# A change to a kernel

A Trainium2 kernel in Tile for eight cores. Each change is traced through the code before it is run; then its result is given, and at the end why.

## The reference

~~~python
import jax, jax.numpy as jnp
from jax import lax
import numpy as np
D_MODEL = 1024
BATCH = 1
SEQ = 1024
DEPTH = 2
LRU_WIDTH = D_MODEL
LRU_HEADS = 8
LRU_HEAD_DIM = LRU_WIDTH // LRU_HEADS
LRU_CONV = 4
LRU_C = 8.0
SC_WIDTH = D_MODEL
SC_HEADS = 8
SC_CONV = 3
POOL_WIDTH = 2 * D_MODEL
POOL_WINDOWS = (2, 4, 8, 16)
POOL_GROUPS = len(POOL_WINDOWS)
POOL_GROUP_DIM = POOL_WIDTH // POOL_GROUPS
EVEN_IN = 2 * LRU_WIDTH + 4 * SC_WIDTH
EVEN_SPLITS = (LRU_WIDTH, 2 * LRU_WIDTH, 2 * LRU_WIDTH + SC_WIDTH,
               2 * LRU_WIDTH + 2 * SC_WIDTH, 2 * LRU_WIDTH + 3 * SC_WIDTH)
N_EVEN = (DEPTH + 1) // 2
N_ODD = DEPTH // 2
EPS = 1e-6
kernel_name = "hybrid_rglru_shortconv_pool_adaln"
def rmsnorm(x, g):
    xf = x.astype(jnp.float32)
    y = xf * lax.rsqrt(jnp.mean(xf * xf, axis=-1, keepdims=True) + EPS)
    return (y * g.astype(jnp.float32)).astype(x.dtype)
def causal_dwconv(x, w, b=None):
    k_width = w.shape[0]
    s = x.shape[1]
    xp = jnp.pad(x, ((0, 0), (k_width - 1, 0), (0, 0)))
    y = xp[:, 0:s] * w[0]
    for k in range(1, k_width):
        y = y + xp[:, k:k + s] * w[k]
    if b is not None:
        y = y + b
    return y
def rg_lru(x, w_a, b_a, w_x, b_x, lam):
    bsz, s, width = x.shape
    xh = x.reshape(bsz, s, LRU_HEADS, LRU_HEAD_DIM)
    r = jax.nn.sigmoid(jnp.einsum('bshi,hij->bshj', xh, w_a).reshape(bsz, s, width) + b_a)
    i = jax.nn.sigmoid(jnp.einsum('bshi,hij->bshj', xh, w_x).reshape(bsz, s, width) + b_x)
    log_a = -LRU_C * r.astype(jnp.float32) * jax.nn.softplus(-lam.astype(jnp.float32))
    a = jnp.exp(log_a)
    mult = jnp.sqrt(-jnp.expm1(2.0 * log_a))
    reset = (jnp.arange(s) == 0)[None, :, None]
    mult = jnp.where(reset, jnp.ones_like(mult), mult)
    u = mult * (i.astype(jnp.float32) * x.astype(jnp.float32))
    def combine(left, right):
        a_l, b_l = left
        a_r, b_r = right
        return a_l * a_r, a_r * b_l + b_r
    _, h = lax.associative_scan(combine, (a, u), axis=1)
    return h.astype(x.dtype)
def causal_window_mean(x, window):
    s = x.shape[1]
    cs = jnp.cumsum(x.astype(jnp.float32), axis=1)
    lag = jnp.pad(cs, ((0, 0), (window, 0), (0, 0)))[:, :s]
    count = jnp.minimum(jnp.arange(1, s + 1), window).astype(jnp.float32)[None, :, None]
    return ((cs - lag) / count).astype(x.dtype)
def even_mixer(h, w_in, conv_w, conv_b, w_a, b_a, w_x, b_x, lam, sc_conv_w, w_out):
    proj = h @ w_in
    xa, ga, gb_post, gc_pre, v, gb = jnp.split(proj, EVEN_SPLITS, axis=-1)
    ya = rg_lru(causal_dwconv(xa, conv_w, conv_b), w_a, b_a, w_x, b_x, lam)
    yb = gb_post * causal_dwconv(gc_pre * v, sc_conv_w)
    y = jnp.concatenate([ya * jax.nn.silu(ga), yb * jax.nn.silu(gb)], axis=-1)
    return y @ w_out
def odd_mixer(h, w_in, w_grp, b_grp, scale, w_out):
    bsz, s, _ = h.shape
    proj = h @ w_in
    v, g = jnp.split(proj, 2, axis=-1)
    vg = v.reshape(bsz, s, POOL_GROUPS, POOL_GROUP_DIM)
    pooled = jnp.stack([causal_window_mean(vg[:, :, k], POOL_WINDOWS[k])
                        for k in range(POOL_GROUPS)], axis=2)
    mixed = jnp.einsum('bsgc,gcd->bsgd', pooled - vg, w_grp).reshape(bsz, s, POOL_WIDTH) + b_grp
    y = mixed * scale * jax.nn.silu(g)
    return y @ w_out
def setup_float32(seed: int = 0) -> dict:
    key = jax.random.key(0)
    ks = jax.random.split(key, 21)
    f32 = jnp.float32
    nrm = lambda k, shape, s: jax.random.normal(k, shape, f32) * s
    d = D_MODEL
    u = jax.random.uniform(ks[12], (N_EVEN, LRU_WIDTH), f32, minval=0.9, maxval=0.999)
    return {
        "x": nrm(ks[0], (BATCH, SEQ, d), 1.0),
        "c": nrm(ks[1], (BATCH, d), 1.0),
        "norm_g": 1.0 + nrm(ks[2], (DEPTH, d), 0.05),
        "mod_w": nrm(ks[3], (DEPTH, d, 3 * d), 0.5 * d ** -0.5),
        "mod_b": nrm(ks[4], (DEPTH, 3 * d), 0.02),
        "hy_w_in": nrm(ks[5], (N_EVEN, d, EVEN_IN), d ** -0.5),
        "hy_conv_w": nrm(ks[6], (N_EVEN, LRU_CONV, LRU_WIDTH), LRU_CONV ** -0.5),
        "hy_conv_b": nrm(ks[7], (N_EVEN, LRU_WIDTH), 0.02),
        "lru_w_a": nrm(ks[8], (N_EVEN, LRU_HEADS, LRU_HEAD_DIM, LRU_HEAD_DIM), LRU_HEAD_DIM ** -0.5),
        "lru_b_a": nrm(ks[9], (N_EVEN, LRU_WIDTH), 0.02),
        "lru_w_x": nrm(ks[10], (N_EVEN, LRU_HEADS, LRU_HEAD_DIM, LRU_HEAD_DIM), LRU_HEAD_DIM ** -0.5),
        "lru_b_x": nrm(ks[11], (N_EVEN, LRU_WIDTH), 0.02),
        "lru_lambda": jnp.log(u) - jnp.log1p(-u),
        "sc_conv_w": nrm(ks[13], (N_EVEN, SC_CONV, SC_WIDTH), SC_CONV ** -0.5),
        "hy_w_out": nrm(ks[14], (N_EVEN, LRU_WIDTH + SC_WIDTH, d), (LRU_WIDTH + SC_WIDTH) ** -0.5),
        "pool_w_in": nrm(ks[15], (N_ODD, d, 2 * POOL_WIDTH), d ** -0.5),
        "pool_w_grp": nrm(ks[16], (N_ODD, POOL_GROUPS, POOL_GROUP_DIM, POOL_GROUP_DIM), POOL_GROUP_DIM ** -0.5),
        "pool_b_grp": nrm(ks[17], (N_ODD, POOL_WIDTH), 0.02),
        "pool_scale": 1.0 + nrm(ks[18], (N_ODD, POOL_WIDTH), 0.1),
        "pool_w_out": nrm(ks[19], (N_ODD, POOL_WIDTH, d), POOL_WIDTH ** -0.5),
        "final_g": 1.0 + nrm(ks[20], (d,), 0.05),
    }
def reference_float32(x, c, norm_g, mod_w, mod_b, hy_w_in, hy_conv_w, hy_conv_b, lru_w_a, lru_b_a,
              lru_w_x, lru_b_x, lru_lambda, sc_conv_w, hy_w_out, pool_w_in, pool_w_grp,
              pool_b_grp, pool_scale, pool_w_out, final_g):
    c_act = jax.nn.silu(c)
    for layer in range(DEPTH):
        mod = c_act @ mod_w[layer] + mod_b[layer]
        shift, scale, gate = jnp.split(mod, 3, axis=-1)
        h = rmsnorm(x, norm_g[layer]) * (1.0 + scale[:, None, :]) + shift[:, None, :]
        if layer % 2 == 0:
            e = layer // 2
            y = even_mixer(h, hy_w_in[e], hy_conv_w[e], hy_conv_b[e], lru_w_a[e], lru_b_a[e],
                           lru_w_x[e], lru_b_x[e], lru_lambda[e], sc_conv_w[e], hy_w_out[e])
        else:
            o = layer // 2
            y = odd_mixer(h, pool_w_in[o], pool_w_grp[o], pool_b_grp[o], pool_scale[o], pool_w_out[o])
        x = x + gate[:, None, :] * y
    return rmsnorm(x, final_g)
_drawn_inputs = setup_float32
def setup_float32(seed=0):
    import zlib
    import numpy as np
    out = dict(_drawn_inputs(seed))
    spreads = {}
    factors = {'hy_conv_b': 7.742,
     'lru_b_a': 64.0,
     'lru_b_x': 44.723,
     'pool_b_grp': 8.0,
     'pool_scale': 2.941}
    for name, (base, spread) in spreads.items():
        noise = np.random.default_rng([zlib.crc32(name.encode()), seed]).standard_normal(out[name].shape)
        drawn = base * np.exp(spread * noise) if base else spread * noise
        out[name] = __import__('jax').numpy.asarray(drawn.astype(out[name].dtype))
    for name, factor in factors.items():
        out[name] = (out[name] * factor).astype(out[name].dtype)
    return out
def setup_inputs():
    return {k: jnp.asarray(v).astype(jnp.bfloat16) for k, v in setup_float32(0).items()}
def reference(**inputs):
    out = reference_float32(**{k: v.astype(jnp.float32) for k, v in inputs.items()})
    return jax.tree.map(lambda v: v.astype(jnp.bfloat16), out)
~~~

## The kernel

This version passes the check below. Parts that the changes do not touch are left out, as marked.

~~~python
import ml_dtypes
import numpy as np
from concourse import mybir, masks
import concourse.bass as bass
from concourse.libnrt import (
    PhysicalAddress,
    get_dma_mask_from_physical,
    logical_to_physical_core_id,
)
AF = mybir.ActivationFunctionType
ALU = mybir.AluOpType
BF = mybir.dt.bfloat16
F32 = mybir.dt.float32
G8 = [list(range(8))]
C8 = ("core_a", "core_b", "hbm")
WINDOWS = (2, 4, 8, 16)
SYNC = mybir.DependencyInfo(mybir.DependencyClass.Sync, mybir.DependencyReason.DATA)
NOSYNC = mybir.DependencyInfo(mybir.DependencyClass.NoSync, mybir.DependencyReason.DATA)
def input_shard_spec():
    return {
        "mod_w": (None, None, C8),
        "mod_b": (None, C8),
# ... lines 23 to 35 left out
def band_table():
# ... lines 37 to 56 left out
    return t.astype(ml_dtypes.bfloat16)
def pair_arm(arm):
    me = arm.pa.phys
    pd = me ^ 1
    return PhysicalAddress.from_phys(pd), get_dma_mask_from_physical(me, pd)
def root_arm(arm):
    rank = arm.logical % 8
    me = logical_to_physical_core_id(arm.logical % 128, arm.node_id_4, trn_type="TRN2")
    pd = logical_to_physical_core_id((arm.logical - rank) % 128, arm.node_id_4, trn_type="TRN2")
    pa = arm.pa
    dst = PhysicalAddress.from_phys(pa.phys - me + pd)
    return rank, dst, (get_dma_mask_from_physical(me, pd) if rank else 0xFFFF)
def kernel(tc, ins, outs):
    nc = tc.nc
    table = nc.inline_tensor(band_table(), name="band_table")
    pid = nc.sync.partition_id()
    x_in = ins["x"][0]
    PE, ACT, DVE, POOL = (mybir.EngineType.PE, mybir.EngineType.Activation, mybir.EngineType.DVE, mybir.EngineType.Pool)
    with (
        tc.sbuf_pool(name="sb", bufs=1) as sb,
        tc.psum_pool(name="ps", bufs=1) as psp,
    ):
        def ps(tag, shape, dt=F32):
            return psp.tile(shape, dt, tag=tag, bufs={"pj": 4, "gt": 4}[tag], name=tag)
        def S(n):
            return slice(n * 512, (n + 1) * 512)
        chain = []
        def ld(out, in_, depth=3):
            i = nc.sync.dma_start(out=out, in_=in_)
            if len(chain) >= depth:
                tc.add_manual_dep(i.ins, chain[-depth].name, SYNC, reason="bounded load queue")
            chain.append(i.ins)
            return i
        with tc.manual_schedule():
            vecA = sb.tile([8, 128], BF, name="vecA")
            vecN = sb.tile([16, 128], BF, name="vecN")
            vecM = sb.tile([6, 128], BF, name="vecM")
            vecB = sb.tile([10, 128], BF, name="vecB")
            vecC = sb.tile([16, 128], BF, name="vecC")
            rows = {}
            def vrow(name, vn, v, r0, ap, n, eng):
                eng.dma_start(out=v[r0:r0 + n, :], in_=ap)
                rows[name] = (vn, r0)
            lamc = sb.tile([128, 1], BF, name="lamc")
            mw0 = sb.tile([128, 8, 384], BF, tag="mw", name="mw0")
            m0v = ins["mod_w"][0].rearrange("(k p) c -> p k c", p=128)
            vrow("c", "A", vecA, 0, ins["c"].rearrange("o (k p) -> (o k) p", p=128), 8, nc.sync)
            nc.sync.dma_start(out=mw0[:, 0:4], in_=m0v[:, 0:4])
            nc.sync.dma_start(out=mw0[:, 4:8], in_=m0v[:, 4:8])
            xt = sb.tile([128, 8, 1024], BF, tag="xt", name="xt")
            xr = x_in.rearrange("(t p) d -> p t d", p=128)
            for t in range(4):
                ld(xt[:, t], xr[:, t], 4)
            vrow("cw", "B", vecB, 0, ins["hy_conv_w"][0], 4, nc.sync)
            vrow("cb", "B", vecB, 4, ins["hy_conv_b"][:, :], 1, nc.sync)
            vrow("ba", "B", vecB, 5, ins["lru_b_a"][:, :], 1, nc.sync)
            vrow("bx", "B", vecB, 6, ins["lru_b_x"][:, :], 1, nc.sync)
            vrow("sw", "B", vecB, 7, ins["sc_conv_w"][0], 3, nc.sync)
            ident = sb.tile([128, 128], BF, name="ident")
            masks.make_identity(nc, ident[:])
            mhalf = sb.tile([128, 2], F32, name="mhalf")
            nc.vector.memset(mhalf[:], -0.5)
            tl = sb.tile([128, 1], F32, name="tl")
            nc.scalar.activation(tl[:], mhalf[:, 0:1], AF.Tanh)
            junk = sb.tile([128, 1024], BF, name="junk")
            nc.vector.memset(junk[:], 0.0)
            idf = sb.tile([128, 128], F32, name="idf")
            nc.vector.tensor_copy(idf[:], ident[:])
            vrow("mb", "M", vecM, 0, ins["mod_b"].rearrange("l (m p) -> (l m) p", p=128), 6, nc.gpsimd)
            vrow("ng", "N", vecN, 0, ins["norm_g"].rearrange("l (k p) -> (l k) p", p=128), 16, nc.gpsimd)
            nc.gpsimd.dma_start(out=lamc[:], in_=ins["lru_lambda"].rearrange("o p -> p o"))
            xap = sb.tile([128, 1027], BF, name="xap")
            zp = sb.tile([128, 1026], BF, name="zp")
            nc.gpsimd.memset(xap[:, 0:3], 0.0)
            nc.gpsimd.memset(zp[:, 0:2], 0.0)
            band = sb.tile([128, 640], BF, name="band")
            def warm(n):
                for _ in range(n):
                    p = ps("gt", [128, 512])
                    nc.tensor.matmul(p[:], ident[:], junk[:, 0:512], start=True, stop=True)
            vts = {}
            def col(name, k=0, n=1):
                vn, r0 = rows[name]
                return vts[vn][:, r0 + k:r0 + k + n]
            def vecs(vn, v, n):
                vts[vn] = sb.tile([128, n], F32, name="vt" + vn)
                p = ps("gt", [128, n], BF)
                nc.tensor.transpose(p[:], v[:], ident[0:n, 0:n])
                nc.vector.tensor_copy(vts[vn][:], p[:])
            def matvec_mm(mw):
                mp = ps("gt", [128, 3])
                for m in range(3):
                    for k in range(8):
                        nc.tensor.matmul(mp[:, m:m + 1], mw[:, k, m * 128:(m + 1) * 128], sc[:, k:k + 1], start=k == 0, stop=k == 7)
                return mp
            def matvec_a(l, mp):
                mc = sb.tile([128, 3], F32, name=f"mc{l}")
                nc.vector.tensor_tensor(out=mc[:], in0=mp[:], in1=col("mb", 3 * l, 3), op=ALU.add)
                return mc
            def matvec_b(l, mc):
                mt = ps("gt", [3, 128])
                nc.tensor.matmul(mt[:], mc[:], idf[:], start=True, stop=True)
                mine = sb.tile([3, 128], F32, name=f"mine{l}")
                i = nc.vector.tensor_copy(mine[:], mt[:])
                return mine, i
            def gather_mod(l, mine):
                mg = sb.tile([24, 128], F32, name=f"mg{l}")
                with tc.collective(replica_groups=G8, shared_outs=[mg[:]], sems=1) as cc:
                    inc = cc.remote_dma_broadcast_einops(mg[:], mine[:], remote_sem=cc.sems[0], repeat="R p f -> S (R p) f")
                    cc.wait_inc(cc.sems[0], inc, acquire=[mg[:]])
                return mg
            def mod_cols(l, mg):
                sp = ps("gt", [128, 24])
                nc.tensor.matmul(sp[:], mg[:], idf[0:24, 0:24], start=True, stop=True)
                md = sb.tile([128, 24], F32, name=f"md{l}")
                nc.vector.tensor_copy(md[:], sp[:])
                amp = sb.tile([128, 8], F32, name=f"amp{l}")
                nc.vector.scalar_tensor_tensor(out=amp[:], in0=md[:, 8:16], scalar=1.0, in1=col("ng", 8 * l, 8), op0=ALU.add, op1=ALU.mult)
                return md[:, 0:8], amp
            def gate_bf(l, mg):
                mgb = sb.tile([24, 128], BF, name=f"mgb{l}")
                nc.vector.tensor_copy(mgb[:], mg[:])
                return mgb
            gds = {}
            def gate_store(l, mgb, eng):
                gds[l] = nc.dram_tensor(f"gate_rows{l}", [8, 128], BF)
                gds[l, "i"] = eng.dma_start(out=gds[l][:, :], in_=mgb[16:24, :])
            def gate_load(l, eng):
                gate = sb.tile([128, 1024], BF, name=f"gate{l}")
                j = eng.dma_start(out=gate[:], in_=gds[l][:, :].rearrange("a b -> (a b)").rearrange("(o d) -> o d", o=1).to_broadcast([128, 1024]))
                tc.add_manual_dep(j.ins, gds[l, "i"].ins.name, SYNC, reason="gate rows are in DRAM")
                return gate
            hT = sb.tile([128, 8, 1024], BF, tag="hT", name="hT")
            ss0 = sb.tile([128, 8], F32, name="ss0")
            r0 = sb.tile([128, 8], F32, name="r0")
            sqj = sb.tile([128, 2, 1024], BF, name="sqj")
            def sq_act(t):
                nc.scalar.activation(sqj[:, 0], xt[:, t], AF.Square, accum_out=ss0[:, t:t + 1])
            def sq_dve(t):
                nc.vector.scalar_tensor_tensor(out=sqj[:, 1], in0=xt[:, t], scalar=1.0, in1=xt[:, t], op0=ALU.mult, op1=ALU.mult, accum_out=ss0[:, t:t + 1])
            def rstd(t, n):
                s = slice(t, t + n)
                nc.gpsimd.tensor_scalar(out=r0[:, s], in0=ss0[:, s], scalar1=1024e-6, scalar2=None, op0=ALU.add)
                nc.gpsimd.tensor_tensor(out=r0[:, s], in0=r0[:, s], in1=mhalf[:, 0:n], op=ALU.pow)
            warm(3)
            vecs("A", vecA, 8)
            sct = sb.tile([128, 8], F32, name="sct")
            nc.scalar.activation(sct[:], col("c", 0, 8), AF.Tanh, scale=0.5)
            nc.vector.scalar_tensor_tensor(out=sct[:], in0=sct[:], scalar=1.0, in1=col("c", 0, 8), op0=ALU.add, op1=ALU.mult)
            sc = sb.tile([128, 8], BF, name="sc")
            nc.vector.tensor_scalar(out=sc[:], in0=sct[:], scalar1=0.5, scalar2=None, op0=ALU.mult)
            warm(4)
            mp0 = matvec_mm(mw0)
# ... lines 210 to 217 left out
            win = sb.tile([128, 6, 8, 128], BF, tag="win", name="win")
            wv = ins["hy_w_in"][0].rearrange("(k p) (j c) -> p j k c", p=128, j=6)
            def ld_win(j, depth):
                for h in range(2):
                    ld(win[:, j, 4 * h:4 * h + 4], wv[:, j, 4 * h:4 * h + 4, bass.ds(pid * 128, 128)], depth)
            wa = sb.tile([128, 2, 128], BF, name="wa")
            first = len(chain)
            ld_win(0, 4)
            tc.add_manual_dep(chain[first], i_mine.ins.name, SYNC, reason="the small gather goes first")
            ld_win(3, 4)
            for t in range(4, 8):
                ld(xt[:, t], xr[:, t], 4)
            ld_win(4, 4)
            nc.sync.dma_start(out=wa[:, 0], in_=ins["lru_w_a"][0, 0])
            nc.sync.dma_start(out=wa[:, 1], in_=ins["lru_w_x"][0, 0])
            for j in (1, 5, 2):
                ld_win(j, 4)
            vrow("bg", "C", vecC, 0, ins["pool_b_grp"].rearrange("o (k p) -> (o k) p", p=128), 8, nc.sync)
            vrow("scl", "C", vecC, 8, ins["pool_scale"].rearrange("o (k p) -> (o k) p", p=128), 8, nc.sync)
            m1v = ins["mod_w"][1].rearrange("(k p) c -> p k c", p=128)
            mw1 = sb.tile([128, 8, 384], BF, tag="mw", name="mw1")
            for q in range(2):
                ld(mw1[:, 4 * q:4 * q + 4], m1v[:, 4 * q:4 * q + 4])
            xo = sb.tile([128, 1024], BF, name="xo")
            ld(xo[:], x_in[bass.ds(pid * 128, 128), :])
            ld(band[:], table[bass.ds(pid, 1), :, :].rearrange("o p c -> (o p) c"))
            wo0 = sb.tile([128, 16, 1024], BF, name="wo0")
            w0v = ins["hy_w_out"][0].rearrange("(k p) c -> p k c", p=128)
            for q in range(16):
                ld(wo0[:, q], w0v[:, q])
            half = pid % 2
            pw = sb.tile([128, 2, 8, 1024], BF, name="pw")
            pwv = ins["pool_w_in"][0].rearrange("(k p) (m c) -> p m k c", p=128, m=2)
            fg = sb.tile([128, 1024], BF, name="fg")
            def ld_pw(m, ks, after):
                n = len(chain)
                for k in ks:
                    ld(pw[:, m, k], pwv[:, m, k, bass.ds(half * 1024, 1024)])
                tc.add_manual_dep(chain[n], after.ins.name, SYNC, reason="the exchange goes first")
            def ld_pw_g():
                for b in range(2):
                    for k in range(0, 8, 2):
                        ld(pw[:, 1, k:k + 2, S(b)], pwv[:, 1, k:k + 2, bass.ds(half * 1024 + b * 512, 512)])
            wgv = ins["pool_w_grp"][0].rearrange("g (k p) c -> p (g k) c", p=128)
            w1v = ins["pool_w_out"][0].rearrange("(k p) c -> p k c", p=128)
            def ld_wo1():
                wg = sb.tile([128, 8, 512], BF, tag="win", name="wg")
                for q in range(4):
                    ld(wg[:, 2 * q:2 * q + 2], wgv[:, 2 * q:2 * q + 2])
                w = sb.tile([128, 8, 1024], BF, tag="hT", name="wo1")
                for q in range(8):
                    ld(w[:, q], w1v[:, q])
                ld(fg[:], ins["final_g"].rearrange("(o d) -> o d", o=1).to_broadcast([128, 1024]))
                return wg, w
            def norm_x(t):
                xh = sb.tile([128, 1024], BF, tag="xh", bufs=4, name="xh")
                nc.vector.tensor_scalar(out=xh[:], in0=xt[:, t], scalar1=r0[:, t:t + 1], scalar2=32.0, op0=ALU.mult, op1=ALU.mult)
                return xh
            def tcol(tp2, k):
                if k < 4:
                    return tp2[0][:, k]
                return tp2[2][:, 0] if k == 7 and len(tp2) == 3 else tp2[1][:, k - 4]
            def norm_T(xh, tp2, i):
                for k in range(8):
                    nc.tensor.transpose(tcol(tp2, k)[:, i * 128:(i + 1) * 128], xh[:, k * 128:(k + 1) * 128], ident[:])
            def norm_out(n, h, tp2, mod):
                shift, amp = mod
                o = n * 512 + h * 256
                for k in KS:
                    src, dst = tcol(tp2, k), hT[:, k, o:o + 256]
                    if k < 4 or (k == 7 and len(tp2) == 3):
                        nc.vector.tensor_scalar(out=dst, in0=src, scalar1=amp[:, k:k + 1], scalar2=shift[:, k:k + 1], op0=ALU.mult, op1=ALU.add)
                    else:
                        nc.scalar.activation(dst, src, AF.Identity, bias=shift[:, k:k + 1], scale=amp[:, k:k + 1])
            KS = (0, 4, 1, 5, 2, 6, 3, 7)
            sq_dve(2)
            sq_act(3)
            spl = sb.tile([128, 1], F32, name="spl")
# ... lines 296 to 300 left out
            warm(5)
            tpa = [ps("pj", [128, 4, 256], BF) for _ in range(2)]
            tpb = [ps("pj", [128, 4, 256], BF) for _ in range(2)]
            norm_T(xh0, tpa, 0)
            norm_T(xh1, tpa, 1)
            vecs("N", vecN, 16)
            vecs("B", vecB, 10)
            mod0 = mod_cols(0, mg0)
            tpb.append(ps("gt", [128, 1, 256], BF))
            norm_T(xh2, tpb, 0)
            norm_T(xh3, tpb, 1)
            norm_out(0, 0, tpa, mod0)
            norm_out(0, 1, tpb, mod0)
            dg = sb.tile([128, 4, 128], BF, name="dg")
# ... lines 315 to 317 left out
            hb = sb.tile([128, 2], F32, name="hb")
            nc.vector.tensor_scalar(out=hb[:], in0=col("ba", 0, 2), scalar1=0.5, scalar2=None, op0=ALU.mult)
            sp4 = sb.tile([128, 4], F32, name="sp4")
# ... lines 321 to 323 left out
            xc = sb.tile([128, 1024], BF, tag="xc", name="xc")
            cvt = sb.tile([128, 512], F32, name="cvt")
            tr = sb.tile([128, 1024], F32, tag="A", name="tr")
            ti = sb.tile([128, 1024], F32, tag="B", name="ti")
            at = sb.tile([128, 1024], F32, tag="C", name="at")
            a2 = sb.tile([128, 1024], F32, tag="D", name="a2")
            th = sb.tile([128, 1024], F32, tag="E", name="th")
            sg = sb.tile([128, 1024], BF, tag="sg", name="sg")
            gcs = sb.tile([128, 1024], BF, tag="gcs", name="gcs")
            sgb = sb.tile([128, 1024], BF, tag="sgb", name="sgb")
            ya = sb.tile([128, 1024], BF, tag="ya", name="ya")
            yb = sb.tile([128, 1024], BF, name="yb")
            def proj(j, n):
                p = ps("pj", [128, 512])
                for k in range(8):
                    nc.tensor.matmul(p[:], win[:, j, k], hT[:, k, S(n)], start=k == 0, stop=k == 7)
                return p
            def proj_halves(js, n, tags):
                p = [ps(t, [128, 512]) for t in tags]
                for h in range(2):
                    o = n * 512 + h * 256
                    for q, j in enumerate(js):
                        for i, k in enumerate(KS):
                            nc.tensor.matmul(p[q][:, h * 256:(h + 1) * 256], win[:, j, k], hT[:, k, o:o + 256], start=i == 0, stop=i == 7)
                return p
            def xa_copy(n, p):
                nc.scalar.copy(xap[:, 3 + n * 512:3 + (n + 1) * 512], p[:])
            def conv_pe(n):
                cv = ps("gt", [128, 512])
                for i in range(4):
                    nc.tensor.matmul(cv[:], dg[:, i], xap[:, i + n * 512:i + n * 512 + 512], start=i == 0, stop=i == 3)
                return cv
            def conv_out(n, cv):
                nc.vector.tensor_scalar(out=xc[:, S(n)], in0=cv[:], scalar1=col("cb"), scalar2=None, op0=ALU.add)
            def conv_dve(n):
                o = n * 512
                for i in range(4):
                    src = xap[:, o + i:o + i + 512]
                    if i == 0:
                        nc.vector.tensor_scalar(out=cvt[:], in0=src, scalar1=col("cw", 0), scalar2=col("cb"), op0=ALU.mult, op1=ALU.add)
                    else:
                        nc.vector.scalar_tensor_tensor(out=cvt[:] if i < 3 else xc[:, S(n)], in0=src, scalar=col("cw", i), in1=cvt[:], op0=ALU.mult, op1=ALU.add)
            def gates_mm(n):
                za = ps("gt", [128, 512])
                nc.tensor.matmul(za[:], wa[:, 0], xc[:, S(n)], start=True, stop=True)
                zx = ps("gt", [128, 512])
                nc.tensor.matmul(zx[:], wa[:, 1], xc[:, S(n)], start=True, stop=True)
                return za, zx
            def gates_in(n, za, zx):
                nc.scalar.activation(tr[:, S(n)], za[:], AF.Tanh, bias=hb[:, 0:1], scale=0.5)
                nc.scalar.activation(ti[:, S(n)], zx[:], AF.Tanh, bias=hb[:, 1:2], scale=0.5)
            def gates_exp(n, both=True):
                if both:
                    nc.scalar.activation(a2[:, S(n)], tr[:, S(n)], AF.Exp, bias=n8, scale=n8)
                nc.scalar.activation(th[:, S(n)], tr[:, S(n)], AF.Tanh, bias=p4, scale=p4)
                nc.scalar.activation(at[:, S(n)], tr[:, S(n)], AF.Exp, bias=n4, scale=n4)
            def gates_dve(n):
                nc.vector.scalar_tensor_tensor(out=th[:, S(n)], in0=a2[:, S(n)], scalar=1.0, in1=th[:, S(n)], op0=ALU.add, op1=ALU.mult)
                nc.vector.scalar_tensor_tensor(out=ti[:, S(n)], in0=ti[:, S(n)], scalar=1.0, in1=xc[:, S(n)], op0=ALU.add, op1=ALU.mult)
            def sc_part1(n):
                p = proj(3, n)
                nc.scalar.copy(gcs[:, S(n)], p[:])
            def sc_part2(n):
                p = proj(4, n)
                nc.vector.tensor_tensor(out=zp[:, 2 + n * 512:2 + (n + 1) * 512], in0=p[:], in1=gcs[:, S(n)], op=ALU.mult)
            cvs = sb.tile([128, 3, 512], F32, name="cvs")
            def sc_conv(n, taps):
                o = n * 512
                nc.gpsimd.tensor_scalar(out=cvs[:, n], in0=zp[:, o:o + 512], scalar1=col("sw", 0), scalar2=None, op0=ALU.mult)
                for i in range(1, taps):
                    nc.gpsimd.tensor_scalar(out=cvs[:, 2], in0=zp[:, o + i:o + i + 512], scalar1=col("sw", i), scalar2=None, op0=ALU.mult)
                    nc.gpsimd.tensor_tensor(out=cvs[:, n], in0=cvs[:, n], in1=cvs[:, 2], op=ALU.add)
                return cvs[:, n]
            def sc_gate(n, cv):
                p = proj(5, n)
                nc.scalar.activation(sgb[:, S(n)], p[:], AF.Silu)
                nc.vector.tensor_tensor(out=sgb[:, S(n)], in0=cv, in1=sgb[:, S(n)], op=ALU.mult)
            def sc_out(n):
                p = proj(2, n)
                nc.vector.tensor_tensor(out=yb[:, S(n)], in0=p[:], in1=sgb[:, S(n)], op=ALU.mult)
            def ga_part(n):
                p = proj(1, n)
                nc.scalar.activation(sg[:, S(n)], p[:], AF.Silu)
            GC = slice(640, 1024)
            def scale_wo0(q):
                return nc.vector.tensor_tensor(out=wo0[:, q:q + 4, GC], in0=wo0[:, q:q + 4, GC], in1=gate0[:, GC].unsqueeze(1).to_broadcast([128, 4, 384]), op=ALU.mult)
            def alltoall(y, name):
                yg = sb.tile([128, 8, 128], BF, name=name)
                with tc.collective(replica_groups=G8, shared_outs=[yg[:]], sems=1) as cc:
                    inc = cc.remote_dma_broadcast_einops(yg[:], y[:], remote_sem=cc.sems[0], rearrange="R p (S f) -> S p R f")
                    cc.wait_inc(cc.sems[0], inc, acquire=[yg[:]])
                return yg
            def lru(n):
                nc.scalar.activation(th[:, S(n)], th[:, S(n)], AF.Sqrt, scale=0.25)
                if n == 0:
                    nc.vector.memset(th[:, 0:1], 0.5)
                nc.vector.tensor_tensor(out=ti[:, S(n)], in0=ti[:, S(n)], in1=th[:, S(n)], op=ALU.mult)
                nc.vector.tensor_tensor_scan(out=a2[:, S(n)], data0=at[:, S(n)], data1=ti[:, S(n)], initial=0.0 if n == 0 else a2[:, 511:512], op0=ALU.mult, op1=ALU.add)
# ... lines 422 to 437 left out
            tpb = [ps("pj", [128, 4, 256], BF) for _ in range(2)]
# ... lines 439 to 476 left out
            scale_wo0(4)
            nc.vector.scalar_tensor_tensor(out=cv1, in0=zp[:, 514:1026], scalar=col("sw", 2), in1=cv1, op0=ALU.mult, op1=ALU.add)
            sc_gate(1, cv1)
            sc_out(1)
# ... lines 481 to 486 left out
            mgb1 = gate_bf(1, mg1)
            gate_store(1, mgb1, nc.gpsimd)
            wg, wo1 = ld_wo1()
            x1 = sb.tile([128, 1024], F32, name="x1")
            x1b = sb.tile([128, 1024], BF, tag="xh", bufs=4, name="x1b")
            sq1 = sb.tile([128, 5], F32, name="sq1")
            nc.gpsimd.memset(sq1[:, 4:5], 1024e-6)
            dr = sb.tile([128, 128], BF, name="dr")
            hr = sb.tile([128, 8, 128], BF, tag="gcs", name="hr")
            hn = [sb.tile([128, 8, 128], BF, tag=("sg", "hn1")[s], name=f"hn{s}") for s in range(2)]
            h1 = [sb.tile([128, 8, 128], BF, name=f"h1{s}") for s in range(2)]
            vs = sb.tile([128, 2, 1024], BF, tag="B", name="vs")
            vh = sb.tile([128, 2, 1024], BF, tag="D", name="vh")
            part = sb.tile([128, 2, 512], BF, tag="ya", name="part")
            rec = sb.tile([128, 2, 512], BF, tag="sgb", name="rec")
            of = sb.tile([128, 1024], BF, tag="xc", name="of")
            sg1 = sb.tile([128, 8, 2, 128], BF, tag="C", name="sg1")
            dT = sb.tile([128, 8, 2, 128], BF, tag="E", name="dT")
            y1 = sb.tile([128, 8, 2, 128], BF, name="y1")
            x2 = sb.tile([128, 1024], F32, tag="A", name="x2")
            x2b = sb.tile([128, 1024], BF, tag="xh", bufs=4, name="x2b")
            sq2 = sb.tile([128, 5], F32, name="sq2")
            nc.gpsimd.memset(sq2[:, 4:5], 1024e-6)
            pre = sb.tile([128, 6], F32, name="pre")
            with tc.collective(
                replica_groups=G8,
                shared_outs=[hn[1][:], vh[:], rec[:], xt[:]],
                sems=8,
            ) as cc:
                def rstd_of(sq, i):
                    nc.vector.tensor_reduce(out=pre[:, i:i + 1], in_=sq[:], op=ALU.add, axis=mybir.AxisListType.X)
                    nc.gpsimd.tensor_tensor(out=pre[:, i + 1:i + 2], in0=pre[:, i:i + 1], in1=mhalf[:, 0:1], op=ALU.pow)
                    return pre[:, i + 1:i + 2]
                def to_partner(dst, src, k):
                    for arm in tc.SwitchCoreId([POOL], n=128):
                        pa, mask = pair_arm(arm)
                        cc.remote_dma(dst, src, remote_sem=cc.sems[k], pid=pa.pnc, routing_id=pa.rid, dma_engine_mask=mask)
                    cc.wait_inc(cc.sems[k], 16, acquire=[dst])
                CH = ((0, 384), (384, 256), (640, 256), (896, 128))
                o0 = [ps("pj", [128, w]) for _, w in CH]
                for i, (c0, w) in enumerate(CH):
                    for k in range(8):
                        nc.tensor.matmul(o0[i][:], yag[:, k], wo0[:, k, c0:c0 + w], start=k == 0, stop=False)
                for i in (2, 3):
                    c0, w = CH[i]
                    nc.tensor.matmul(o0[i][:], ident[:], xo[:, c0:c0 + w], start=False, stop=False)
                def x1_mm(i):
                    c0, w = CH[i]
                    c = slice(c0, c0 + w)
                    po = o0[i][:]
                    for k in range(8):
                        nc.tensor.matmul(po, ybg[:, k], wo0[:, 8 + k, c], start=False, stop=k == 7)
                    if i < 2:
                        nc.vector.tensor_tensor(out=x1[:, c], in0=po, in1=gate0[:, c], op=ALU.mult)
                        nc.vector.tensor_tensor(out=x1b[:, c], in0=x1[:, c], in1=xo[:, c], op=ALU.add)
                        nc.scalar.activation(junk[:, c], x1b[:, c], AF.Square, accum_out=sq1[:, i:i + 1])
                    else:
                        nc.vector.tensor_copy(x1b[:, c], po)
                def x1_sq(i):
                    c = slice(CH[i][0], CH[i][0] + CH[i][1])
                    nc.scalar.activation(junk[:, c], o0[i][:], AF.Square, accum_out=sq1[:, i:i + 1])
                def raw_T(ks, act):
                    t = ps("gt", [128, len(ks), 128], BF)
                    for i, k in enumerate(ks):
                        nc.tensor.transpose(t[:, i], x1b[:, k * 128:(k + 1) * 128], ident[:])
                    return [(k, t[:, i], k in act) for i, k in enumerate(ks)]
                def raw_out(ts):
                    for k, t, on_act in ts:
                        if on_act:
                            nc.scalar.activation(hr[:, k], t, AF.Identity, scale=amp1[:, k:k + 1])
                        else:
                            nc.vector.tensor_scalar(out=hr[:, k], in0=t, scalar1=amp1[:, k:k + 1], scalar2=None, op0=ALU.mult)
# ... lines 559 to 569 left out
                p = [ps("pj", [128, 512]) for _ in range(2)]
                def v0_mm(k):
                    for b in range(2):
                        nc.tensor.matmul(p[b][:], hr[:, k], pw[:, 0, k, S(b)], start=k == 0, stop=k == 7)
# ... lines 574 to 597 left out
                def h_shift(s):
                    for k in range(8):
                        nc.vector.tensor_scalar(out=h1[s][:, k], in0=hn[s][:, k], scalar1=shift1[:, k:k + 1], scalar2=None, op0=ALU.add)
# ... lines 601 to 607 left out
                def v1_mm():
                    p = [ps("pj", [128, 512]) for _ in range(2)]
                    for k in range(8):
                        for b in range(2):
                            nc.tensor.matmul(p[b][:], hn[1][:, k], pw[:, 0, k, S(b)], start=k == 0, stop=k == 7)
                    nc.scalar.copy(vs[:, 1, S(0)], p[0][:])
                    nc.vector.tensor_copy(vs[:, 1, S(1)], p[1][:])
                def g_mm(s, b, tag="pj"):
                    p = ps(tag, [128, 4, 128])
                    for i in range(4):
                        t = b * 4 + i
                        for k in range(8):
                            nc.tensor.matmul(p[:, i], pw[:, 1, k, t * 128:(t + 1) * 128], h1[s][:, k], start=k == 0, stop=k == 7)
                    nc.scalar.activation(sg1[:, b * 4:b * 4 + 4, s], p[:], AF.Silu)
                def g_scale(s, b):
                    for t in range(b * 4, b * 4 + 4):
                        nc.vector.tensor_scalar(out=sg1[:, t, s], in0=sg1[:, t, s], scalar1=col("scl", t), scalar2=None, op0=ALU.mult)
                def scale_wo1(eng, q):
                    eng.tensor_tensor(out=wo1[:, q], in0=wo1[:, q], in1=gate1[:], op=ALU.mult)
                g_mm(0, 0, "gt")
                g_scale(0, 0)
                v1_mm()
                inc = cc.remote_dma_broadcast_einops(vh[:].rearrange("p s f -> p (s f)"), vs[112:128].rearrange("p s f -> p (s f)"), remote_sem=cc.sems[1], repeat="R p f -> S (R p) f")
                cc.wait_inc(cc.sems[1], inc, acquire=[vh[:]])
                for q in range(5, 8):
                    scale_wo1(nc.gpsimd, q)
                h_shift(1)
                g_mm(0, 1)
                scale_wo1(nc.vector, 0)
                scale_wo1(nc.vector, 1)
                g_scale(0, 1)
                scale_wo1(nc.vector, 2)
                scale_wo1(nc.vector, 3)
                g_mm(1, 0)
                g_scale(1, 0)
                scale_wo1(nc.vector, 4)
                g_mm(1, 1)
                for b in range(2):
                    for s in range(2):
                        sg_ = s * 2 + b
                        p = ps("gt", [128, 4, 128])
                        for i in range(4):
                            t = b * 4 + i
                            c = slice(t * 128, (t + 1) * 128)
                            nc.tensor.matmul(p[:, i], vs[:, s, c], band[:, sg_ * 128:(sg_ + 1) * 128], start=True, stop=False)
                            nc.tensor.matmul(p[:, i, 0:16], vs[:, 1 - s, c], band[:, 512 + sg_ * 16:512 + (sg_ + 1) * 16], start=False, stop=False)
                            nc.tensor.matmul(p[:, i, 0:16], vh[:, 1 - s, c], band[:, 576 + sg_ * 16:576 + (sg_ + 1) * 16], start=False, stop=True)
                        if s == 0:
                            nc.scalar.copy(dT[:, b * 4:b * 4 + 4, s], p[:])
                        else:
                            nc.vector.tensor_copy(dT[:, b * 4:b * 4 + 4, s], p[:])
                g_scale(1, 1)
                for b in range(2):
                    for i2 in range(2):
                        p = ps("pj", [128, 2, 256])
                        for i in range(2):
                            t = b * 4 + i2 * 2 + i
                            d0 = (i2 * 2 + i) * 128
                            for k in range(4):
                                nc.tensor.matmul(p[:, i], wg[:, b * 4 + k, d0:d0 + 128], dT[:, b * 4 + k].rearrange("p s f -> p (s f)"), start=k == 0, stop=k == 3)
                        for i in range(2):
                            t = b * 4 + i2 * 2 + i
                            nc.vector.scalar_tensor_tensor(out=y1[:, t].rearrange("p s f -> p (s f)"), in0=p[:, i], scalar=col("bg", t), in1=sg1[:, t].rearrange("p s f -> p (s f)"), op0=ALU.add, op1=ALU.mult)
                p = [ps("gt", [128, 512]) for _ in range(2)]
                for n in range(2):
                    for k in range(8):
                        nc.tensor.matmul(p[n][:], y1[:, k, 1], wo1[:, k, S(n)], start=k == 0, stop=k == 7)
                    nc.scalar.copy(part[:, n, 0:256], p[n][:, 0:256])
                    nc.vector.tensor_copy(part[:, n, 256:512], p[n][:, 256:512])
                    to_partner(rec[:, n], part[:, n], 2 + n)
                def final_g(i):
                    c = slice(CH[i][0], CH[i][0] + CH[i][1])
                    nc.vector.scalar_tensor_tensor(out=x2b[:, c], in0=x2[:, c], scalar=32.0, in1=fg[:, c], op0=ALU.mult, op1=ALU.mult)
                p = [ps("pj", [128, w]) for _, w in CH]
                for i, (c0, w) in enumerate(CH):
                    c = slice(c0, c0 + w)
                    rc = rec[:].rearrange("p n f -> p (n f)")[:, c]
                    po = p[i][:]
                    for k in range(8):
                        nc.tensor.matmul(po, y1[:, k, 0], wo1[:, k, c], start=k == 0, stop=False)
                    nc.tensor.matmul(po, ident[:], rc, start=False, stop=True)
                    nc.vector.tensor_tensor(out=x2[:, c], in0=po, in1=x1[:, c], op=ALU.add)
                    nc.scalar.activation(junk[:, c], x2[:, c], AF.Square, accum_out=sq2[:, i:i + 1])
                    if i == 1:
                        final_g(0)
                final_g(1)
                r2 = rstd_of(sq2, 2)
                final_g(2)
                final_g(3)
                nc.vector.tensor_scalar(out=of[:], in0=x2b[:], scalar1=r2, scalar2=None, op0=ALU.mult)
                for arm in tc.SwitchCoreId([POOL], n=256):
                    rank, pa, mask = root_arm(arm)
                    if rank >= 4:
                        for h in range(2):
                            cc.remote_dma(xt[:, rank, S(h)], of[:, S(h)], remote_sem=cc.sems[5 + 2 * h], pid=pa.pnc, routing_id=pa.rid, dma_engine_mask=mask)
                    elif rank:
                        cc.remote_dma(xt[:, rank], of[:], remote_sem=cc.sems[4], pid=pa.pnc, routing_id=pa.rid, dma_engine_mask=mask)
                    cc.remote_dma(xt[:, 0], of[:], remote_sem=cc.sems[6], pid=arm.pa.pnc, routing_id=arm.pa.rid, dma_engine_mask=0xFFFF)
                    cc.wait_inc(cc.sems[6], 16, acquire=[xt[:, 0] if rank == 0 else xt[:]])
                    if rank == 0:
                        cc.wait_inc(cc.sems[4], 3 * 16, acquire=[xt[:, 1:4]])
                        cc.wait_inc(cc.sems[5], 4 * 8, acquire=[xt[:, 4:8, S(0)]])
                        cc.wait_inc(cc.sems[7], 4 * 8, acquire=[xt[:, 4:8, S(1)]])
            ov = outs[0][0].rearrange("(r p) d -> p r d", p=128)
            nc.sync.dma_start(out=ov[:, 0], in_=xt[:, 0])
            nc.sync.dma_start(out=ov[:, 1:4], in_=xt[:, 1:4])
            nc.scalar.dma_start(out=ov[:, 4:8, S(0)], in_=xt[:, 4:8, S(0)])
            nc.sync.dma_start(out=ov[:, 4:8, S(1)], in_=xt[:, 4:8, S(1)])
~~~

## The check

Each version is built for the chip and then run in the instruction-level simulator with its race detector on. The run must end, and the outputs must be finite and agree with the reference within bounds. A version can fail by a data race, a semaphore race, a deadlock, NaN or inf, wrong values, a read of memory that it has not written, or a refusal by the build. The simulator fills memory that was never written with NaN and refuses most reads of bytes that still belong to an earlier tile. Tile gives a tile its slot at its first write; tiles of one tag take their slots in the order in which the code first writes them, while other ready work may be reordered; a deadlock over slots is found when the kernel is built.

## Change 1, to the kernel above

~~~diff
--- before.py
+++ after.py
@@ -103,10 +103,12 @@
             vrow("c", "A", vecA, 0, ins["c"].rearrange("o (k p) -> (o k) p", p=128), 8, nc.sync)
             nc.sync.dma_start(out=mw0[:, 0:4], in_=m0v[:, 0:4])
             nc.sync.dma_start(out=mw0[:, 4:8], in_=m0v[:, 4:8])
-            xt = sb.tile([128, 8, 1024], BF, tag="xt", name="xt")
+            xtf = sb.tile([128, 8, 513], F32, tag="xt", name="xt")
+            xt = xtf[:].bitcast(BF)
+            nc.gpsimd.memset(xtf[:, :, 512:513], 1.0)
             xr = x_in.rearrange("(t p) d -> p t d", p=128)
             for t in range(4):
-                ld(xt[:, t], xr[:, t], 4)
+                ld(xt[:, t, 0:1024], xr[:, t], 4)
             vrow("cw", "B", vecB, 0, ins["hy_conv_w"][0], 4, nc.sync)
             vrow("cb", "B", vecB, 4, ins["hy_conv_b"][:, :], 1, nc.sync)
             vrow("ba", "B", vecB, 5, ins["lru_b_a"][:, :], 1, nc.sync)
@@ -191,9 +193,9 @@
             r0 = sb.tile([128, 8], F32, name="r0")
             sqj = sb.tile([128, 2, 1024], BF, name="sqj")
             def sq_act(t):
-                nc.scalar.activation(sqj[:, 0], xt[:, t], AF.Square, accum_out=ss0[:, t:t + 1])
+                nc.scalar.activation(sqj[:, 0], xt[:, t, 0:1024], AF.Square, accum_out=ss0[:, t:t + 1])
             def sq_dve(t):
-                nc.vector.scalar_tensor_tensor(out=sqj[:, 1], in0=xt[:, t], scalar=1.0, in1=xt[:, t], op0=ALU.mult, op1=ALU.mult, accum_out=ss0[:, t:t + 1])
+                nc.vector.scalar_tensor_tensor(out=sqj[:, 1], in0=xt[:, t, 0:1024], scalar=1.0, in1=xt[:, t, 0:1024], op0=ALU.mult, op1=ALU.mult, accum_out=ss0[:, t:t + 1])
             def rstd(t, n):
                 s = slice(t, t + n)
                 nc.gpsimd.tensor_scalar(out=r0[:, s], in0=ss0[:, s], scalar1=1024e-6, scalar2=None, op0=ALU.add)
@@ -226,7 +228,7 @@
             tc.add_manual_dep(chain[first], i_mine.ins.name, SYNC, reason="the small gather goes first")
             ld_win(3, 4)
             for t in range(4, 8):
-                ld(xt[:, t], xr[:, t], 4)
+                ld(xt[:, t, 0:1024], xr[:, t], 4)
             ld_win(4, 4)
             nc.sync.dma_start(out=wa[:, 0], in_=ins["lru_w_a"][0, 0])
             nc.sync.dma_start(out=wa[:, 1], in_=ins["lru_w_x"][0, 0])
@@ -271,7 +273,7 @@
                 return wg, w
             def norm_x(t):
                 xh = sb.tile([128, 1024], BF, tag="xh", bufs=4, name="xh")
-                nc.vector.tensor_scalar(out=xh[:], in0=xt[:, t], scalar1=r0[:, t:t + 1], scalar2=32.0, op0=ALU.mult, op1=ALU.mult)
+                nc.vector.tensor_scalar(out=xh[:], in0=xt[:, t, 0:1024], scalar1=r0[:, t:t + 1], scalar2=32.0, op0=ALU.mult, op1=ALU.mult)
                 return xh
             def tcol(tp2, k):
                 if k < 4:
@@ -504,13 +506,14 @@
             dT = sb.tile([128, 8, 2, 128], BF, tag="E", name="dT")
             y1 = sb.tile([128, 8, 2, 128], BF, name="y1")
             x2 = sb.tile([128, 1024], F32, tag="A", name="x2")
-            x2b = sb.tile([128, 1024], BF, tag="xh", bufs=4, name="x2b")
+            x2f = sb.tile([128, 513], F32, tag="E", name="x2f")
+            x2b = x2f[:].bitcast(BF)
             sq2 = sb.tile([128, 5], F32, name="sq2")
-            nc.gpsimd.memset(sq2[:, 4:5], 1024e-6)
+            nc.gpsimd.memset(sq2[:, 3:4], 1024e-6)
             pre = sb.tile([128, 6], F32, name="pre")
             with tc.collective(
                 replica_groups=G8,
-                shared_outs=[hn[1][:], vh[:], rec[:], xt[:]],
+                shared_outs=[hn[1][:], vh[:], rec[:], xtf[:]],
                 sems=8,
             ) as cc:
                 def rstd_of(sq, i):
@@ -642,6 +645,7 @@
                 g_scale(1, 0)
                 scale_wo1(nc.vector, 4)
                 g_mm(1, 1)
+                nc.scalar.activation(pre[:, 5:6], sq2[:, 3:4], AF.Sqrt)
                 for b in range(2):
                     for s in range(2):
                         sg_ = s * 2 + b
@@ -675,41 +679,46 @@
                     nc.scalar.copy(part[:, n, 0:256], p[n][:, 0:256])
                     nc.vector.tensor_copy(part[:, n, 256:512], p[n][:, 256:512])
                     to_partner(rec[:, n], part[:, n], 2 + n)
-                def final_g(i):
-                    c = slice(CH[i][0], CH[i][0] + CH[i][1])
-                    nc.vector.scalar_tensor_tensor(out=x2b[:, c], in0=x2[:, c], scalar=32.0, in1=fg[:, c], op0=ALU.mult, op1=ALU.mult)
-                p = [ps("pj", [128, w]) for _, w in CH]
-                for i, (c0, w) in enumerate(CH):
+                OW = ((0, 512), (512, 256), (768, 128), (896, 128))
+                rf = rec[:].rearrange("p n f -> p (n f)")
+                rs = x2f[:, 512:513]
+                p = [ps("pj", [128, w]) for _, w in OW]
+                nc.vector.tensor_tensor(out=x1[:, 0:512], in0=x1[:, 0:512], in1=rf[:, 0:512], op=ALU.add)
+                for i, (c0, w) in enumerate(OW):
                     c = slice(c0, c0 + w)
-                    rc = rec[:].rearrange("p n f -> p (n f)")[:, c]
                     po = p[i][:]
+                    if i == 3:
+                        nc.tensor.matmul(po, ident[:], x1b[:, c], start=True, stop=False)
                     for k in range(8):
-                        nc.tensor.matmul(po, y1[:, k, 0], wo1[:, k, c], start=k == 0, stop=False)
-                    nc.tensor.matmul(po, ident[:], rc, start=False, stop=True)
-                    nc.vector.tensor_tensor(out=x2[:, c], in0=po, in1=x1[:, c], op=ALU.add)
-                    nc.scalar.activation(junk[:, c], x2[:, c], AF.Square, accum_out=sq2[:, i:i + 1])
-                    if i == 1:
-                        final_g(0)
-                final_g(1)
-                r2 = rstd_of(sq2, 2)
-                final_g(2)
-                final_g(3)
-                nc.vector.tensor_scalar(out=of[:], in0=x2b[:], scalar1=r2, scalar2=None, op0=ALU.mult)
+                        nc.tensor.matmul(po, y1[:, k, 0], wo1[:, k, c], start=k == 0 and i < 3, stop=k == 7 and i < 3)
+                    if i < 3:
+                        nc.vector.tensor_tensor(out=x2[:, c], in0=po, in1=x1[:, c], op=ALU.add)
+                        nc.scalar.activation(junk[:, c], x2[:, c], AF.Square, accum_out=sq2[:, i:i + 1])
+                        nc.vector.scalar_tensor_tensor(out=x2b[:, c], in0=x2[:, c], scalar=32.0, in1=fg[:, c], op0=ALU.mult, op1=ALU.mult)
+                        if i == 0:
+                            nc.vector.tensor_tensor(out=x1[:, 512:896], in0=x1[:, 512:896], in1=rf[:, 512:896], op=ALU.add)
+                    else:
+                        nc.tensor.matmul(po, ident[:], rf[:, c], start=False, stop=True)
+                        nc.vector.tensor_reduce(out=pre[:, 2:3], in_=sq2[:, 0:4], op=ALU.add, axis=mybir.AxisListType.X)
+                        nc.scalar.activation(junk[:, c], po, AF.Square, accum_out=sq2[:, 4:5])
+                        nc.scalar.activation(pre[:, 3:4], sq2[:, 4:5], AF.Sqrt, bias=pre[:, 2:3])
+                        nc.vector.scalar_tensor_tensor(out=x2b[:, c], in0=po, scalar=32.0, in1=fg[:, c], op0=ALU.mult, op1=ALU.mult)
+                nc.vector.reciprocal(rs, pre[:, 3:4])
+                nc.vector.tensor_scalar(out=of[:], in0=x2b[:, 0:1024], scalar1=rs, scalar2=None, op0=ALU.mult)
+                PC = (slice(0, 448), slice(448, 513))
                 for arm in tc.SwitchCoreId([POOL], n=256):
                     rank, pa, mask = root_arm(arm)
-                    if rank >= 4:
+                    if rank:
                         for h in range(2):
-                            cc.remote_dma(xt[:, rank, S(h)], of[:, S(h)], remote_sem=cc.sems[5 + 2 * h], pid=pa.pnc, routing_id=pa.rid, dma_engine_mask=mask)
-                    elif rank:
-                        cc.remote_dma(xt[:, rank], of[:], remote_sem=cc.sems[4], pid=pa.pnc, routing_id=pa.rid, dma_engine_mask=mask)
-                    cc.remote_dma(xt[:, 0], of[:], remote_sem=cc.sems[6], pid=arm.pa.pnc, routing_id=arm.pa.rid, dma_engine_mask=0xFFFF)
-                    cc.wait_inc(cc.sems[6], 16, acquire=[xt[:, 0] if rank == 0 else xt[:]])
+                            cc.remote_dma(xtf[:, rank, PC[h]], x2f[:, PC[h]], remote_sem=cc.sems[4 + h], pid=pa.pnc, routing_id=pa.rid, dma_engine_mask=mask)
+                    cc.remote_dma(xtf[:, 0, PC[1]], x2f[:, PC[1]], remote_sem=cc.sems[6], pid=arm.pa.pnc, routing_id=arm.pa.rid, dma_engine_mask=0xFFFF)
+                    cc.wait_inc(cc.sems[6], 16, acquire=[xtf[:, 0] if rank == 0 else xtf[:]])
                     if rank == 0:
-                        cc.wait_inc(cc.sems[4], 3 * 16, acquire=[xt[:, 1:4]])
-                        cc.wait_inc(cc.sems[5], 4 * 8, acquire=[xt[:, 4:8, S(0)]])
-                        cc.wait_inc(cc.sems[7], 4 * 8, acquire=[xt[:, 4:8, S(1)]])
+                        for h in range(2):
+                            cc.wait_inc(cc.sems[4 + h], 3 * 16 + 4 * 8, acquire=[xtf[:, 1:8, PC[h]]])
             ov = outs[0][0].rearrange("(r p) d -> p r d", p=128)
-            nc.sync.dma_start(out=ov[:, 0], in_=xt[:, 0])
-            nc.sync.dma_start(out=ov[:, 1:4], in_=xt[:, 1:4])
-            nc.scalar.dma_start(out=ov[:, 4:8, S(0)], in_=xt[:, 4:8, S(0)])
-            nc.sync.dma_start(out=ov[:, 4:8, S(1)], in_=xt[:, 4:8, S(1)])
+            nc.sync.dma_start(out=ov[:, 0], in_=of[:])
+            for r in range(1, 8):
+                for h in ((slice(0, 512), slice(512, 1024)) if r == 1 else (slice(0, 1024),)):
+                    nc.vector.tensor_scalar(out=xt[:, r, h], in0=xt[:, r, h], scalar1=xtf[:, r, 512:513], scalar2=None, op0=ALU.mult)
+                    (nc.sync if r % 2 else nc.scalar).dma_start(out=ov[:, r, h], in_=xt[:, r, h])
~~~

### Trace

1. The hunks, in order.
 - a: `xtf` [128,8,513] F32 in tag "xt"; `xt` is its BF view [128,8,1026]; Pool memset of column 512; loads go to `0:1024`.
 - b: `sq_act`, `sq_dve`, the later loads and `norm_x` take `0:1024`.
 - c: `x2f` [128,513] F32 in tag "E", with `x2b` as its BF view, leaving tag "xh". The sq2 memset moves from column 4 to 3. `shared_outs` names `xtf[:]`.
 - d: a dummy Sqrt into `pre[:, 5:6]` after `g_mm(1, 1)`.
 - e: the final loop uses `OW`, adds rec into x1 on DVE, and uses Sqrt plus reciprocal instead of pow.
 - f: remote DMAs of `x2f` pieces on sems 4, 5, 6; sem 7 drops out.
 - g: output row 0 comes from `of`; rows 1..7 are scaled locally and then stored.

2. Hunk a, shapes. 513 F32 is 2052 bytes, or 1026 BF. Row t starts at byte 2052t, a multiple of 4, so both dtypes are aligned. BF 0:1024 fills bytes 0..2047 and F32 column 512 is bytes 2048..2051, so data and scale do not overlap. The memset writes SBUF from Pool, which is allowed. It is the first write of `xtf`, and no other printed tile has tag "xt".

3. Space: "xt" grows from 16384 to 16416 bytes per partition. "E" needs max(4096, 4096, 2052), which is unchanged, and "xh" keeps four slots of 2048. The growth is 32 bytes. A rough sum of the printed tiles comes near 205 KiB against about 208 usable by the Trainium skill's SBUF page; left-out lines prevent an exact total. A 32-byte refusal is not shown.

4. Hunk b. Does any printed reader still take the whole 1026-wide row? `sqj[:, 0]` pairs with `xt[:, t, 0:1024]`, `sq_dve` slices both inputs, `norm_x` slices, and both load loops slice. Uses in left-out lines are not visible. All printed shapes match at 1024.

5. Hunk c, tag "E" with one slot: th, then dT, then x2f. dT is first written in the band loop; its last readers are the `wg` matmuls. The first write of x2f is the `x2b[:, c]` write at i = 0, which comes after those matmuls and also after `y1` and the partner exchange. The order of first writes follows the code and no dT read is issued later, so the slot closes without a cycle.

6. x1b stays in "xh" and gains a late reader at i = 3. Could a later tile of that tag replace it? x2b was the only later printed one, and it has left the tag. The slot survives.

7. sq2 columns: 0, 1, 2 get chunks 0..2, column 3 holds 1024e-6, column 4 gets chunk 3. `tensor_reduce` reads `sq2[:, 0:4]`, all written. Sqrt then takes column 4 plus `pre[:, 2:3]`, i.e. sqrt(sum + 1024e-6). Its reciprocal times 32 equals rsqrt(mean + 1e-6). Correct and strictly positive, so no NaN arises.

8. Hunk d reads `sq2[:, 3:4]`, set by Pool long before. Does `pre[:, 5:6]` hit a live value? The printed uses are columns 2 and 3; the call of `rstd_of` for sq1 is left out, so its index cannot be settled. Silu in `g_mm(1, 1)` precedes the dummy on ACT.

9. Hunk e, the accumulation groups. OW = 512, 256, 128, 128 gives four "pj" tiles of at most 2048 bytes, one per bank.
 - i = 0: k = 0 starts, k = 7 stops; x2 = po + x1, where x1[0:512] already includes rec.
 - i = 1, 2: columns 512:896 of x1 had rec added at the end of trip 0, before their x2 adds on DVE.
 - i = 3: ident·x1b starts, eight matmuls neither start nor stop, ident·rec stops.

 Each group has its own bank and exactly one start.

10. Is residual x included once in chunk 3? For CH index 3, `o0` accumulates `ident·xo[896:1024]`, and `x1b` is `tensor_copy(x1b[:, c], po)` over 896:1024. That matches OW's last chunk; the residual becomes bf16, a small rounding. For the other columns the earlier code added `x1` alone to products plus rec, so x1 must hold the residual by then; the line that does it is left out. `x1[:, 896:]` and `x2[:, 896:]` are not needed here.

11. rec availability: `to_partner` acquires `rec[:, n]` for n = 0, 1 before these reads in the code. `rf[:, 0:512]` lies in n = 0 and 512:1024 in n = 1. DVE waits there, but both `part` copies precede it on DVE, so the partner's data is not held back by it.

12. Cross-engine order at i = 3. The DVE reduce waits for ACT's Square of chunk 2, which does not depend on that reduce. ACT then squares po and runs Sqrt with bias from the reduce. DVE reads po beside ACT's Square in one bank; by the Trainium skill's PSUM page simultaneous reads collide, but Tile serializes same-bank pairs of two engines within a tensor. No cycle, no conflict. DVE takes only one PSUM input in each instruction.

13. Hunk f bytes: PC[0] covers F32 0:448, BF 0:896, chunks 0..2. PC[1] covers 448:513, BF 896:1024 plus rs. All 513 columns are written before the sends: x2b at i = 0..3, `rs` by reciprocal. F32 patterns made of two finite bf16 are finite.

14. Semaphore counts. Earlier, ranks 1..3 added 16 per DMA (wait 3*16) and ranks 4..7 added 8 per DMA (wait 4*8). Masks are unchanged. Each rank now sends one DMA per half: 48 + 32 = 80 on sems 4 and 5, which equals the wait. Reaching 80 needs every increment, so no subset can satisfy it. Sem 6 receives 16 from its own core and is waited at 16. Sems 2 and 3 stay with the partner exchange.

15. Root acquires `xtf[:, 0]` and `xtf[:, 1:8, PC[h]]`, which together cover rows 1..7 fully before DVE scales them. Other ranks acquire `xtf[:]`. The early loads, memset and norm reads of the shared buffer precede the collective that lists `xtf[:]`, so readiness still covers its bytes.

16. Hunk g on non-root cores: rows 1..7 hold the x loads, and column 512 holds 1.0 from the memset, so nothing unwritten is read. On root it is the sender's rs. Scaling is exactly in place, and each store follows its own multiply through Tile's dependency. Row 0 is `of`, root's own block, matching `(r p)`.

17. Weighing: no printed line gives a failure. Residual doubts are the tight space and the left-out `pre` index. The riskiest new access is the scale by `xtf[:, r, 512:513]`; the memset closes it on non-root cores, and the wait for `3 * 16 + 4 * 8` with `acquire=[xtf[:, 1:8, PC[h]]]` closes it on root. The forecast is that the version passes.

Verdict before the run: it passes the check (chance of passing: 84 in 100).

### Result

The version passed the check.

## Why change 1 passed

A near version produced NaN or inf:

~~~text
concourse.bass_interp.WorkerFailure: Worker process crashed during simulation: 1 (exit code 1), 4 (exit code 1)
Worker 1 raised NotImplementedError: DVE TensorScalarPtr wait:S[Activation_88]>=72 out=[dt.bfloat16@of_757_set:[[1024, 128], [1, 1024]]] in=[dt.bfloat16@x2b_762_set:[[1026, 128], [1, 1024]], dt.float32@x2b_762_set+512:[[513, 128], [1, 1]]] op0=AluOpType.divide reverse0=False op1=AluOpType.bypass reverse1=False apply_transpose=False is_tensor_scalar_addr=False is_scalar_tensor_tensor=False is_tensor_tensor_scan=False negate_second_output=False  update:S[DVE_88]++1 layer=timed_kernel: divide has no VectorE implementation on trn2 (neuron-cc rejects it); use GpSimd
[cut]
~~~

From that version to this one (the hunks that bear on the fault; 3 others are left out):

~~~diff
--- before.py
+++ after.py
@@ -680,5 +682,5 @@
                 OW = ((0, 512), (512, 256), (768, 128), (896, 128))
                 rf = rec[:].rearrange("p n f -> p (n f)")
-                root = x2b[:, 1024:1026].bitcast(F32)
+                rs = x2f[:, 512:513]
                 p = [ps("pj", [128, w]) for _, w in OW]
                 nc.vector.tensor_tensor(out=x1[:, 0:512], in0=x1[:, 0:512], in1=rf[:, 0:512], op=ALU.add)
@@ -700,22 +702,23 @@
                         nc.vector.tensor_reduce(out=pre[:, 2:3], in_=sq2[:, 0:4], op=ALU.add, axis=mybir.AxisListType.X)
                         nc.scalar.activation(junk[:, c], po, AF.Square, accum_out=sq2[:, 4:5])
-                        nc.scalar.activation(root, sq2[:, 4:5], AF.Sqrt, bias=pre[:, 2:3])
+                        nc.scalar.activation(pre[:, 3:4], sq2[:, 4:5], AF.Sqrt, bias=pre[:, 2:3])
                         nc.vector.scalar_tensor_tensor(out=x2b[:, c], in0=po, scalar=32.0, in1=fg[:, c], op0=ALU.mult, op1=ALU.mult)
-                nc.vector.tensor_scalar(out=of[:], in0=x2b[:, 0:1024], scalar1=root, scalar2=None, op0=ALU.divide)
-                PC = (slice(0, 896), slice(896, 1026))
+                nc.vector.reciprocal(rs, pre[:, 3:4])
+                nc.vector.tensor_scalar(out=of[:], in0=x2b[:, 0:1024], scalar1=rs, scalar2=None, op0=ALU.mult)
+                PC = (slice(0, 448), slice(448, 513))
                 for arm in tc.SwitchCoreId([POOL], n=256):
                     rank, pa, mask = root_arm(arm)
                     if rank:
                         for h in range(2):
-                            cc.remote_dma(xt[:, rank, PC[h]], x2b[:, PC[h]], remote_sem=cc.sems[4 + h], pid=pa.pnc, routing_id=pa.rid, dma_engine_mask=mask)
-                    cc.remote_dma(xt[:, 0, PC[1]], x2b[:, PC[1]], remote_sem=cc.sems[6], pid=arm.pa.pnc, routing_id=arm.pa.rid, dma_engine_mask=0xFFFF)
-                    cc.wait_inc(cc.sems[6], 16, acquire=[xt[:, 0] if rank == 0 else xt[:]])
+                            cc.remote_dma(xtf[:, rank, PC[h]], x2f[:, PC[h]], remote_sem=cc.sems[4 + h], pid=pa.pnc, routing_id=pa.rid, dma_engine_mask=mask)
+                    cc.remote_dma(xtf[:, 0, PC[1]], x2f[:, PC[1]], remote_sem=cc.sems[6], pid=arm.pa.pnc, routing_id=arm.pa.rid, dma_engine_mask=0xFFFF)
+                    cc.wait_inc(cc.sems[6], 16, acquire=[xtf[:, 0] if rank == 0 else xtf[:]])
                     if rank == 0:
                         for h in range(2):
-                            cc.wait_inc(cc.sems[4 + h], 3 * 16 + 4 * 8, acquire=[xt[:, 1:8, PC[h]]])
+                            cc.wait_inc(cc.sems[4 + h], 3 * 16 + 4 * 8, acquire=[xtf[:, 1:8, PC[h]]])
             ov = outs[0][0].rearrange("(r p) d -> p r d", p=128)
             nc.sync.dma_start(out=ov[:, 0], in_=of[:])
             for r in range(1, 8):
                 for h in ((slice(0, 512), slice(512, 1024)) if r == 1 else (slice(0, 1024),)):
-                    nc.vector.tensor_scalar(out=xt[:, r, h], in0=xt[:, r, h], scalar1=xt[:, r, 1024:1026].bitcast(F32), scalar2=None, op0=ALU.divide)
+                    nc.vector.tensor_scalar(out=xt[:, r, h], in0=xt[:, r, h], scalar1=xtf[:, r, 512:513], scalar2=None, op0=ALU.mult)
                     (nc.sync if r % 2 else nc.scalar).dma_start(out=ov[:, r, h], in_=xt[:, r, h])
~~~

The easiest place to break is the final scaling: the scale factor, a reciprocal, now lies in column 512 of the sent rows, and both `of[:]` and rows 1 to 7 use it as a per-partition scalar. Here `nc.vector.reciprocal(rs, pre[:, 3:4])` forms the factor and both `tensor_scalar` lines use `op0=ALU.mult`. The VectorE page describes reciprocal and multiply for that engine.

The near version took the root itself and had `op0=ALU.divide` in both places. Its worker 1 stopped on the `of` instruction: "divide has no VectorE implementation on trn2 (neuron-cc rejects it); use GpSimd". The deciding rule comes from that message. The heading says NaN or inf, but the printed text is a NotImplementedError and shows no NaN; worker 4's message is cut.

The values stay right: sqrt(sum + 1024e-6) is 32 times the root of mean + 1e-6, and x2b carries the factor 32.0. Root's rows 1 to 7 wait for 3 * 16 + 4 * 8 = 80 on `cc.sems[4 + h]`. That `wait_inc` only declares the count; the later accesses of the acquired `xtf` bytes wait. On the other cores the memset leaves 1.0 in column 512. A chip: not run.

The trace in hindsight. The forecast was right. Steps 7 and 14 carried it: the reciprocal gives the right norm, and 48 + 32 = 80 needs every sender. Step 7 tested the value of the reciprocal but no step tested that VectorE has the operations, which is where the near version stopped. The 205 KiB of step 3 cannot be confirmed: several helpers that create tiles are called only in left-out lines, so the sum depends on lines that are not shown. The result settles that the space suffices, and the doubt in step 8 over `pre` columns. Steps 3, 4, 8 and 10 rested partly on left-out lines.

To carry over. When a multiply by a reciprocal and a divide by a root are exchanged in a `tensor_scalar`, check that the named engine implements that ALU operation: the message refuses `divide` on VectorE for trn2.
